# A change to a kernel

A Trainium2 kernel in raw Bass. Each change is traced through the code before it is run; then its result is given, and at the end why.

## The inputs

From the reference program:

~~~python
D_MODEL = 2048
BATCH = 1
SEQ = 256
DEPTH = 2
N_A_LAYERS = DEPTH // 2
N_B_LAYERS = DEPTH - N_A_LAYERS
RWKV_HEAD = 64
RWKV_HEADS = D_MODEL // RWKV_HEAD
D_DECAY_LORA = max(32, int(round(1.8 * D_MODEL ** 0.5 / 32)) * 32)
D_AAA_LORA = max(32, int(round(1.8 * D_MODEL ** 0.5 / 32)) * 32)
D_GATE_LORA = max(32, int(round(0.6 * D_MODEL ** 0.8 / 32)) * 32)
GN_EPS = 64e-5
MOBA_HEAD_DIM = 128
MOBA_HEADS = D_MODEL // MOBA_HEAD_DIM
MOBA_BLOCK = 256
MOBA_TOPK = 3
MOBA_Q_CHUNK = 32
NEG = -1e30
D_FF = ((8 * D_MODEL // 3 + 255) // 256) * 256
ALPHA = (2 * DEPTH) ** 0.25
BETA = (8 * DEPTH) ** -0.25
LN_EPS = 1e-5
kernel_name = "yoco_rwkv7_moba_deepnorm"
_drawn_inputs = setup_inputs
def setup_inputs(seed: int = 0) -> dict:
    key = jax.random.key(seed)
    ks = iter(jax.random.split(key, 40))
    f32 = jnp.float32
    D, F, H, N = D_MODEL, D_FF, RWKV_HEADS, RWKV_HEAD
    A, Bn = N_A_LAYERS, N_B_LAYERS
    HD = MOBA_HEADS * MOBA_HEAD_DIM
    def dense(shape, fan_in, scale=1.0):
        return jax.random.normal(next(ks), shape, f32) * (scale * fan_in ** -0.5)
    def noise(shape, s):
        return jax.random.normal(next(ks), shape, f32) * s
    ratio = jnp.arange(D, dtype=f32) / (D - 1)
    w0_base = -6.0 + 5.0 * ratio ** 0.85 + 0.5
    return {
        "x": jax.random.normal(next(ks), (BATCH, SEQ, D), f32),
        "a_mix": jax.random.uniform(next(ks), (A, 6, D), f32, 0.1, 0.9),
        "a_w_r": dense((A, D, D), D),
        "a_w_k": dense((A, D, D), D),
        "a_w_v": dense((A, D, D), D),
        "a_w_o": dense((A, D, D), D, BETA),
        "a_w0": w0_base[None, :] + noise((A, D), 0.1),
        "a_w1": dense((A, D, D_DECAY_LORA), D, 0.1),
        "a_w2": dense((A, D_DECAY_LORA, D), D_DECAY_LORA, 0.1),
        "a_a0": noise((A, D), 0.1),
        "a_a1": dense((A, D, D_AAA_LORA), D, 0.1),
        "a_a2": dense((A, D_AAA_LORA, D), D_AAA_LORA, 0.1),
        "a_g1": dense((A, D, D_GATE_LORA), D),
        "a_g2": dense((A, D_GATE_LORA, D), D_GATE_LORA),
        "a_k_k": 0.85 + noise((A, D), 0.02),
        "a_k_a": 1.0 + noise((A, D), 0.02),
        "a_r_k": -0.04 + noise((A, H, N), 0.02),
        "a_lnx_w": 1.0 + noise((A, D), 0.02),
        "a_lnx_b": noise((A, D), 0.02),
        "kv_w_k": dense((D, HD), D),
        "kv_w_v": dense((D, HD), D),
        "b_w_q": dense((Bn, D, HD), D),
        "b_w_o": dense((Bn, HD, D), HD, BETA),
        "ffn_w_gate": dense((DEPTH, D, F), D),
        "ffn_w_up": dense((DEPTH, D, F), D),
        "ffn_w_down": dense((DEPTH, F, D), F, BETA),
        "ln1_w": 1.0 + noise((DEPTH, D), 0.02),
        "ln1_b": noise((DEPTH, D), 0.02),
        "ln2_w": 1.0 + noise((DEPTH, D), 0.02),
        "ln2_b": noise((DEPTH, D), 0.02),
    }
def setup_inputs(seed=0):
    import zlib
    import numpy as np
    out = dict(_drawn_inputs(seed))
    spreads = {}
    factors = {'a_w1': 8.0,
     'a_w2': 8.0,
     'a_a0': 5.771,
     'a_a1': 8.0,
     'a_a2': 8.0,
     'a_k_k': 8.0,
     'a_k_a': 8.0,
     'a_r_k': 7.811,
     'a_lnx_w': 8.0,
     'a_lnx_b': 8.0}
    for name, (base, spread) in spreads.items():
        noise = np.random.default_rng([zlib.crc32(name.encode()), seed]).standard_normal(out[name].shape)
        drawn = base * np.exp(spread * noise) if base else spread * noise
        out[name] = __import__('jax').numpy.asarray(drawn.astype(out[name].dtype))
    for name, factor in factors.items():
        out[name] = (out[name] * factor).astype(out[name].dtype)
    return out
~~~

## The kernel

This version passes the check below. Parts that the changes do not touch are left out, as marked.

~~~python
from contextlib import ExitStack
import numpy as np
import concourse.bass as bass
from concourse import mybir
F32 = mybir.dt.float32
F32R = mybir.dt.float32r
ALU = mybir.AluOpType
ACT = mybir.ActivationFunctionType
AX = mybir.AxisListType
P = 128
D = 2048
T = 256
TT = T // P
KT = D // P
NB = 512
NJ = D // NB
FF = 5632
FT = FF // P
# ... lines 19 to 24 stand in the diff
LG = 256
HD = 64
CHUNK = 64
PAIRS = D // P
GROUPS = PAIRS // 2
LEVELS = 6
HEADS = 16
DEPTH = 2
ALPHA = float((2 * DEPTH) ** 0.25)
LN_EPS = 1e-5
# ... lines 35 to 63 left out
PH = {}
# ... lines 65 to 68 left out
    PH[_name] = (_c, _j)
    _c += _jobs * _per
    _j += _jobs
CHUNKS = _c
class Count:
    def __init__(self, sem):
        self.sem, self.base, self.n = sem, 0, 0
    def up(self, ins):
# ... lines 77 to 81 left out
        self.start, self.per = self.n, per
# ... lines 83 to 87 left out
def trunk(nc, x, rows, rwkv_rows, lora, w, consts, ln_rows, y):
    with ExitStack() as ctx:
        def sem(name):
            return ctx.enter_context(nc.semaphore(name))
        def sb(name, shape, dt=F32, stack=ctx):
            return stack.enter_context(nc.sbuf_tensor(name, shape, dt))
        raw = sb("raw", [P, RING, KC, NB])
        with ExitStack() as early:
            rec2 = sb("rec2", [P, 8192], stack=early)
        whi = sb("whi", [P, RING, KC, NB], F32R)
        wlo = sb("wlo", [P, RING, KC, NB], F32R)
        ident = sb("ident", [P, P])
        mixT = sb("mixT", [P, 6 * KT])
        lnT = sb("lnT", [P, 2 * 2 * 2 * KT])
        stats = sb("stats", [P, TT, NJ, 6])
        mv = sb("mv", [P, TT, 2])
# ... lines 104 to 109 stand in the diff
        with ExitStack() as early:
            a2t = sb("a2t", [P, 8192], stack=early)
        ahi = sb("ahi", [P, KT, T], F32R)
        alo = sb("alo", [P, KT, T], F32R)
        with ExitStack() as early:
            big = sb("big", [P, 124 * 256], stack=early)
        common = sb("common", [P, 36 * 256])
        hThi = sb("hThi", [P, FT, T], F32R)
        hTlo = sb("hTlo", [P, FT, T], F32R)
        ps = ctx.enter_context(nc.psum_tensor("ps", [P, 8, NB], F32))
        def carve(base, at, *shape):
            n = int(np.prod(shape))
            v = base[:, at:at + n]
            if len(shape) == 1:
                return v
            names = "abcd"[:len(shape)]
            return v.rearrange(f"p ({' '.join(names)}) -> p {' '.join(names)}", **{q: n for q, n in zip(names[:-1], shape[:-1])})
        KB = 256
# ... lines 128 to 133 left out
        R_ = carve(big, 40 * KB, TT, D)
        V_ = carve(big, 56 * KB, TT, D)
# ... lines 136 to 173 left out
        XS = tmp("big", 4 * CHUNK)
        y_sq, par = tmp("mix", TT, 2 * P), tmp("mix", 2, 2 * P)
        KN_ = carve(big, 88 * KB, TT, D)
        bsum = sb("bsum", [P, TT, 2 * PAIRS])
        npar = [carve(big, (104 + 6 * n) * KB, 3, NB) for n in range(2)]
# ... lines 179 to 187 stand in the diff
        stg = [carve(big, (88 + 6 * n) * KB, 3, TT, 2 * P) for n in range(2)]
        QKT = [carve(big, (100 + 4 * n) * KB, 2, 4 * P) for n in range(2)]
        Sm = [carve(big, (108 + 3 * n) * KB, 2, 3 * P) for n in range(2)]
        PT = [carve(big, (114 + 3 * n) * KB, 2, 3 * P) for n in range(2)]
        asm = [sb(f"asm{n}", [P, 3, 2, 2]) for n in range(2)]
        cap = carve(big, 120 * KB, 3 * P)
        raw_landed = [sem(f"raw_landed{s}") for s in range(RING)]
        hi_done, split_done, chunk_used = sem("hi_done"), sem("split_done"), sem("chunk_used")
        bank_free = [sem("bank_free0"), sem("bank_free1")]
        x_in = [sem(f"x_in{b}") for b in range(NJ)]
        rows_in, g1_in, wa1_in, wa2_in, id_in = (sem(n) for n in ("rows_in", "g1_in", "wa1_in", "wa2_in", "id_in"))
        xt_made, xt_copied, xx_done, rows_made = (
            sem(n) for n in ("xt_made", "xt_copied", "xx_done", "rows_made"))
        lmix_done, lora1_made, lora1_copied, ones_set, lora2_made, lora2_copied = (
            sem(n) for n in ("lmix_done", "lora1_made", "lora1_copied", "ones_set", "lora2_made", "lora2_copied"))
        mix_done, mixhi_done, act_ready = sem("mix_done"), sem("mixhi_done"), sem("act_ready")
        dve_step = sem("dve_step")
        masks_in, g2_in, h0_in, wb_in, cap_in = (sem(n) for n in ("masks_in", "g2_in", "h0_in", "wb_in", "cap_in"))
        cum_made, cum_read, decay_done, nat_done = (sem(n) for n in ("cum_made", "cum_read", "decay_done", "nat_done"))
        ix_set, iz_made, iz_set, ixt_made, ixt_set, first_set, moved = (
            sem(n) for n in ("ix_set", "iz_made", "iz_set", "ixt_made", "ixt_set", "first_set", "moved"))
        y_centred, y_squared = sem("y_centred"), sem("y_squared")
        names = ("tr_made arT_set bkT_set g_made g_set av_made av_set uhw_made uhw_set "
                 "post_made s_made s_set y_made y_set")
        lq = [{n: sem(f"lane{s}_{n}") for n in names.split()} for s in range(2)]
        par_in, zz_done, idle_set, y_normed, pool_step = (sem(n) for n in ("par_in", "zz_done", "idle_set", "y_normed", "pool_step"))
        npar_in, sq_asked, sq_done = [sem("npar_in0"), sem("npar_in1")], sem("sq_asked"), sem("sq_done")
# ... lines 215 to 220 stand in the diff
        al = [{n: sem(f"heads{s}_{n}") for n in anames.split()} for s in range(2)]
        y_out = sem("y_out")
        block = ctx.enter_context(nc.Block())
        @block.sync
        def _(sp):
            def chunk(c, s, src):
                if not isinstance(c, int) or c >= RING:
                    sp.wait_ge(split_done, c - (RING - 1))
                sp.dma_start(raw[:, s], src.rearrange("(k p) n -> p k n", p=P)).then_inc(raw_landed[s], 16)
            def stream(c0, mats, kt, col):
                for n, m in enumerate(mats):
# ... lines 232 to 238 stand in the diff
                        for b in range(2):
# ... lines 240 to 249 stand in the diff
            blocks(PH["proj"][0] + NJ * CJ, [w["r"]], KT, NJ)
            blocks(PH["proj"][0] + 2 * NJ * CJ, [w["v"]], KT, NJ)
# ... lines 252 to 270 stand in the diff
            nc.gpsimd.memset(idle[:], 0.0).then_inc(idle_set, 1)
            pool.wait_ge(idle_set, 1)
            def wait_aside(k, ready, value):
                pool.wait_ge(ready, value)
                nc.gpsimd.tensor_tensor(idle[:, k:k + 1], idle[:, 0:1], idle[:, 0:1], ALU.mult)
            nc.gpsimd.dma_start(ident[:], consts[:, C_ID:C_ID + P]).then_inc(id_in, 16)
            for b in range(NJ):
                cs = slice(b * NB, (b + 1) * NB)
                nc.gpsimd.dma_start(xn[:, :, cs], xv[:, :, cs]).then_inc(x_in[b], 16)
# ... lines 280 to 285 left out
            for dst, m, bias in ((w2, "w2", "w0"), (a2, "a2", "a0")):
                nc.gpsimd.dma_start(dst[0:LR], lora[m]).then_inc(wa2_in, 16)
                nc.gpsimd.dma_start(dst[LR:LR + 1], lora[bias]).then_inc(wa2_in, 16)
# ... lines 289 to 299 left out
            def then(k, ins):
                pstep.up(ins)
                wait_aside(k, pool_step, pstep.now())
            def naturals(g):
                cs = slice(g * 2 * P, (g + 1) * 2 * P)
# ... lines 305 to 314 left out
            def finish(i):
                cs = slice(i * 2 * P, (i + 1) * 2 * P)
                yv, vv = R_[:, :, cs], V_[:, :, cs].rearrange("p t (h i) -> p t h i", i=HD)
# ... lines 318 to 340 left out
            lnw = lambda n: ln_rows[n // 2, n % 2].partition_broadcast(P)
            def load_wb(n, ready, value):
                pool.wait_ge(ready, value)
                nc.gpsimd.dma_start(wb, lnw(n)).then_inc(wb_in, 16)
# ... lines 345 to 347 left out
            def stage(i, s, which):
                cs = bass.ds(i * (4 * P) + 2 * s * P, 2 * P)
                if which == "qk":
                    nc.gpsimd.tensor_copy(stg[s][:, 0], Qn[:, :, cs])
                    nc.gpsimd.tensor_copy(stg[s][:, 1], Kn[:, :, cs]).then_inc(al[s]["qk_staged"], 1)
                else:
                    nc.gpsimd.tensor_copy(stg[s][:, 2], Vn[:, :, cs]).then_inc(al[s]["v_staged"], 1)
            q0 = PH["kvq"][1] + 2 * NJ
            pool.wait_ge(bank_free[0], q0 // 2 + 2)
            pool.wait_ge(bank_free[1], q0 // 2 + 1)
            for which in ("qk", "v"):
                for s in range(2):
                    stage(0, s, which)
            with pool.Fori(0, HEADS // 4 - 1) as i:
                for n, (which, used) in enumerate((("qk", "qk_tr"), ("v", "o_made"))):
                    for s in range(2):
# ... lines 364 to 370 stand in the diff
        def _(pe):
            mm, tr = nc.tensor.matmul, nc.tensor.transpose
            def chunk(c, ch, parity, kt, hi, lo):
                s = (ch + (CF * parity if kt == FT else 0)) % RING
                pe.wait_ge(split_done, c + (ch + 1))
                for k2 in range(KC):
                    k = ch * KC + k2
                    for t in range(TT):
                        o, tok = ps[:, 2 * parity + t, :], slice(t * P, (t + 1) * P)
                        mm(o, hi[:, k, tok], whi[:, s, k2, :], start=(k == 0), stop=False)
                        mm(o, hi[:, k, tok], wlo[:, s, k2, :], start=False, stop=False)
                        last = mm(o, lo[:, k, tok], whi[:, s, k2, :], start=False, stop=(k == kt - 1))
                last.then_inc(chunk_used, 1)
            def job(c, u, parity, kt, hi, lo):
# ... lines 385 to 390 stand in the diff
                    for k2 in range(KC):
                        for t in range(TT):
                            k = g * KC + k2
                            last = tr(ps[:, 4 + g % 4, k2 * T + t * P:k2 * T + (t + 1) * P], src[:, t, k * P:(k + 1) * P], ident[:])
                    last.then_inc(made, 1)
                if src is not None:
                    for g in range(4):
                        transposes(g)
                pe.wait_ge(bank_free[0], u + 1)
                for ch in range(CJ):
                    pe.wait_ge(ready, ready0 + ch + 1)
                    chunk(c, ch, 0, KT, ahi, alo)
                    if src is not None and ch + 4 < CJ:
                        transposes(ch + 4)
            def jobs(c0, j0, n, kt, hi, lo):
                per = kt // KC
                with pe.Fori(0, n // 2) as i:
                    for b in range(2):
                        job(i * (2 * per) + (c0 + b * per), i + j0 // 2, b, kt, hi, lo)
            pe.wait_ge(id_in, 16)
            for g in range(KT // KC):
                pe.wait_ge(x_in[g * KC * P // NB], 16)
# ... lines 413 to 458 left out
            def decays(g):
                cs = slice(g * 2 * P, (g + 1) * 2 * P)
# ... lines 461 to 633 left out
            for n in range(NJ):
                for t in range(TT):
                    for k in range(2):
                        last = mm(ps[:, 2 * n + t, :], hg[:, k, t * P:(t + 1) * P], g2[:, k, n * NB:(n + 1) * NB], start=(k == 0), stop=(k == 1))
                last.then_inc(gate_made, 1)
# ... lines 639 to 649 stand in the diff
                u0 = layer * FB
                def h_transposes(i):
                    pe.wait_ge(bank_free[1], i + (j0 // 2 + 2 - u0))
                    for f in range(4):
                        for t in range(TT):
                            last = tr(ps[:, 4 + f // 2, (f % 2) * T + t * P:(f % 2) * T + (t + 1) * P], gtmp[:, t, f * P:(f + 1) * P], ident[:])
                    last.then_inc(h_tr, 1)
                normed_job(2 * layer, f"up{layer}")
                with pe.Fori(0, FB - 1) as i:
                    job(i * (2 * CJ) + (c0 + 2 * CJ), i + (j0 // 2 + 1), 0, KT, ahi, alo)
                    h_transposes(i + u0)
                    job(i * (2 * CJ) + (c0 + 3 * CJ), i + (j0 // 2 + 1), 1, KT, ahi, alo)
# ... lines 662 to 668 stand in the diff
            for b in range(2):
                pe.wait_ge(bank_free[b], PH["ao"][1] // 2 + 1)
            pe.wait_ge(cap_in, 16)
            with pe.Fori(0, HEADS // 4) as i:
                one = i + 1
# ... lines 674 to 692 left out
                for q, b, st, qkt, sm, pt in lane:
                    pe.wait_ge(q["pt_set"], one)
                    pe.wait_ge(q["v_staged"], one)
                    for h in range(2):
                        v = st[:, 2, :, h * P:(h + 1) * P]
                        mm(ps[:, b + 2 + h, 0:T], v[:, 0], pt[:, h, 0:2 * P], start=True, stop=False, skip_group_check=True)
                        last = mm(ps[:, b + 2 + h, P:T], v[:, 1], pt[:, h, 2 * P:3 * P], start=False, stop=True, skip_group_check=True)
# ... lines 700 to 706 stand in the diff
            A = nc.scalar.activation
            def split_hi(c, u, n):
                for ch in range(n):
                    s = ch % RING
                    act.wait_ge(raw_landed[s], (u + ch // RING + 1) * 16)
                    if not isinstance(c, int) or c + ch >= RING:
                        act.wait_ge(chunk_used, c + (ch - RING + 1))
                    nc.scalar.copy(whi[:, s], raw[:, s]).then_inc(hi_done, 1)
            for g in range(KT // KC):
                act.wait_ge(xt_made, g + 1)
                nc.scalar.copy(xT[:, g * KC:(g + 1) * KC, 1:T + 1], ps[:, 4 + g % 4, :].rearrange("p (k t) -> p k t", k=KC)).then_inc(xt_copied, 1)
            act.wait_ge(rows_made, 2)
            nc.scalar.copy(mixT[:], ps[:, 0, 0:6 * KT]).then_inc(bank_free[0], 1)
            nc.scalar.copy(lnT[:], ps[:, 2, 0:P]).then_inc(bank_free[1], 1)
            split_hi(0, 0, RING)
            act.wait_ge(lora1_made, 1)
            A(hw[0:LR], ps[0:LR, 4, 0:T], ACT.Tanh).then_inc(lora1_copied, 1)
            act.wait_ge(lora1_made, 2)
            nc.scalar.copy(ha[0:LR], ps[0:LR, 5, 0:T]).then_inc(lora1_copied, 1)
            act.wait_ge(lora1_made, 3)
            for m in range(2):
                A(hg[:, m], ps[:, 6 + m, 0:T], ACT.Sigmoid).then_inc(lora1_copied, 1)
# ... lines 729 to 768 left out
            def turned(g):
                for a, q in enumerate(lq):
                    act.wait_ge(q["tr_made"], g + 1)
                    nc.scalar.copy(RI[g % 2][:, a, :, 0:2].rearrange("p j n c -> p n j c"),
                                   ps[:, 4 + 2 * a].rearrange("p (n j c) -> p n j c", n=2, j=4)).then_inc(q["arT_set"], 1)
                    if g:
                        act.wait_ge(q["g_made"], g)
                    nc.scalar.copy(BK[:, a], ps[:, 5 + 2 * a].rearrange("p (n t c) -> p n t c", n=2, t=TT)).then_inc(q["bkT_set"], 1)
# ... lines 777 to 836 left out
            split_hi(PH["wo"][0], PH["wo"][0] // RING, RING)
            squares(GROUPS - 2)
            outputs(GROUPS - 1)
            squares(GROUPS - 1)
# ... lines 841 to 866 stand in the diff
                def hidden_hi(i, f0):
                    act.wait_ge(h_tr, i + 1)
                    A(hThi[:, f0, :], ps[:, 4:6, :].rearrange("p a (k t) -> p (a k) t", k=2), ACT.Copy).then_inc(hhi_done, 1)
                split_hi(c0 + RING, c0 // RING + 1, CJ)
                act.wait_ge(chunk_used, c0 + CJ)
                A(gtmp, ps[:, 0:2, :], ACT.Silu).then_inc(bank_free[0], 1)
                split_hi(c0 + RING + CJ, c0 // RING + 1 + CJ // RING, CJ)
                act.wait_ge(h_done, (1 if layer == 0 else 3) * TT)
                with act.Fori(0, FB - 1) as i:
                    c = i * (2 * CJ) + (c0 + 2 * CJ)
                    u = i * (2 * CJ // RING) + (c0 + 2 * CJ) // RING
                    split_hi(c + RING, u + 1, CJ)
                    act.wait_ge(h_tr, i + (u0 + 1))
                    act.wait_ge(chunk_used, c + CJ)
                    A(gtmp, ps[:, 0:2, :], ACT.Silu).then_inc(bank_free[0], 1)
# ... lines 882 to 892 stand in the diff
                if b == 0:
                    act.wait_ge(h_done, 2 * TT)
                act.wait_ge(chunk_used, c + (b + 1) * CJ)
                nc.scalar.copy(Kn[:, :, b * NB:(b + 1) * NB], ps[:, 2 * b:2 * b + 2, :]).then_inc(bank_free[b], 1)
# ... lines 897 to 899 left out
            act.wait_ge(bank_free[0], PH["ao"][1] // 2 + 1)
            act.wait_ge(bank_free[1], PH["ao"][1] // 2 + 1)
            with act.Fori(0, HEADS // 4) as i:
# ... lines 903 to 911 left out
                for s, q in enumerate(al):
                    act.wait_ge(q["pt_made"], one)
                    nc.scalar.copy(PT[s], ps[:, 4 * s:4 * s + 2, 0:3 * P]).then_inc(q["pt_set"], 1)
                for s, q in enumerate(al):
# ... lines 916 to 922 stand in the diff
            V = nc.vector
            step = Count(dve_step)
            def then(ins):
                step.up(ins)
                dve.wait_ge(dve_step, step.now())
            def rsqrt_seed(dst, src, t):
                I32 = mybir.dt.int32
# ... lines 930 to 935 left out
            def rsqrt(dst, src, t):
                rsqrt_seed(dst, src, t)
                for _ in range(3):
                    newton(dst, src, t)
            def split_lo(c, n, s0=0):
                for ch in range(n):
                    s = (s0 + ch) % RING
                    dve.wait_ge(hi_done, c + (ch + 1))
                    V.tensor_tensor(wlo[:, s], raw[:, s], whi[:, s].bitcast(F32), ALU.subtract).then_inc(split_done, 1)
# ... lines 945 to 963 left out
            def mix_split(n, m):
                for g in range(KT // KC):
# ... lines 966 to 969 left out
                    for k2 in range(KC):
                        ins = mixed(mtmp[:, g % 2, k2], m, g * KC + k2)
# ... lines 972 to 979 left out
            def quiet(c0, n, kt=KT, last=False):
                per = kt // KC
# ... lines 982 to 987 left out
            def normalise(n, part):
                cs = slice(n * NB, (n + 1) * NB)
# ... lines 990 to 1021 left out
            def bcast_row(v):
                return v.unsqueeze(1).broadcast_to([P, TT, v.shape[-1]])
# ... lines 1024 to 1076 left out
            def group_norm(i, part):
                cs = slice(i * 2 * P, (i + 1) * 2 * P)
                yv = R_[:, :, cs]
# ... lines 1080 to 1112 left out
            for s in range(GROUPS):
                more = s + 1 < GROUPS
                def norm(part):
                    if s >= 2:
                        group_norm(s - 2, part)
# ... lines 1118 to 1158 left out
            for n in range(NJ):
                dve.wait_ge(gate_made, n + 1)
                c = slice(n * NB, (n + 1) * NB)
                V.tensor_tensor(R_[:, :, c], R_[:, :, c], ps[:, 2 * n:2 * n + 2, :], ALU.mult).then_inc(gated, 1)
            for g in range(KT // KC):
# ... lines 1164 to 1178 stand in the diff
                    cs = slice(b * NB, (b + 1) * NB)
                    V.scalar_tensor_tensor(out=Zn[:, :, cs], in0=H[:, :, cs], scalar=ALPHA, in1=ps[:, 2 * (b % 2):2 * (b % 2) + 2, :],
# ... lines 1181 to 1214 stand in the diff
                def multiply(c_end, up_seen):
                    dve.wait_ge(bank_free[0], up_seen)
                    dve.wait_ge(chunk_used, c_end)
                    V.tensor_tensor(gtmp, gtmp, ps[:, 2:4, :], ALU.mult).then_inc(bank_free[1], 1)
                def hidden_lo(i, f0):
                    dve.wait_ge(hhi_done, i + 1)
# ... lines 1221 to 1227 stand in the diff
                    split_lo(c + RING, CJ)
                    hidden_lo(i + u0, bass.ds(i * 4, 4))
                    split_lo(c + (RING + CJ), CJ)
# ... lines 1231 to 1242 stand in the diff
            dve.wait_ge(cap_in, 16)
            with dve.Fori(0, HEADS // 4) as i:
                step.enter(i, 2 * 3)
                one = i + 1
# ... lines 1247 to 1249 left out
                for s, q in enumerate(al):
# ... lines 1251 to 1255 left out
                    V.tensor_scalar(mx, mx, NEG / SCALE, -SCALE, ALU.max, ALU.mult).then_inc(q["nm_set"], 1)
                for s, q in enumerate(al):
# ... lines 1258 to 1261 left out
                    V.tensor_tensor(sm[:, :, P:3 * P], sm[:, :, P:3 * P], rs[:, 1].unsqueeze(2).broadcast_to([P, 2, 2 * P]),
                                    ALU.mult).then_inc(q["p_normed"], 1)
                for s, q in enumerate(al):
                    dve.wait_ge(q["ohi_set"], one)
                    hs = bass.ds(i * 4 + 2 * s, 2)
# ... lines 1267 to 1281 stand in the diff
    from concourse.bass_utils import run_bass_kernel_spmd as run
    nc = bacc.Bacc("TRN2", target_bir_lowering=False, num_devices=1)
    arrays = {}
    def give(name, a):
# ... lines 1286 to 1302 left out
~~~

## The check

Each version is built for the chip and then run in the instruction-level simulator with its race detector on. The run must end, and the outputs must be finite and agree with the reference within bounds. A version can fail by a data race, a semaphore race, a deadlock, NaN or inf, wrong values, a read of memory that it has not written, or a refusal by the build. The simulator fills memory that was never written with NaN and refuses most reads of bytes that still belong to an earlier tile.

## Change 1, to the kernel above

~~~diff
--- before.py
+++ after.py
@@ -19,6 +19,7 @@
 FB = FF // NB
 KC = 2
 RING = 4
+PLAIN = 3
 CJ = KT // KC
 CF = FT // KC
 LR = 96
@@ -104,6 +105,7 @@
         var = sb("var", [P, TT])
         rstd = sb("rstd", [P, TT])
         small = sb("small", [P, 32])
+        half_var = sb("half_var", [P, TT])
         gsm = sb("gsm", [P, 5, 8])
         nsmall = sb("nsmall", [P, 48])
         idle = sb("idle", [P, 10])
@@ -179,9 +181,10 @@
         ntmp = carve(big, 36 * KB, TT, NB)
         H = carve(common, 0, TT, D)
         Zn = carve(common, 16 * KB, TT, D)
-        ltmp = carve(common, 32 * KB, 2, KC, T)
+        hF = carve(a2t, KT * T, KT, T)
         gtmp = carve(common, 32 * KB, TT, NB)
         wb = carve(big, 40 * KB, 2, D)
+        wb_last = carve(a2t, 0, 2, D)
         Kn = carve(big, 40 * KB, TT, D)
         Vn = carve(big, 56 * KB, TT, D)
         Qn = carve(big, 72 * KB, TT, D)
@@ -215,6 +218,7 @@
         nk_done = sem("nk_done")
         gate_made, gated = sem("gate_made"), sem("gated")
         z_tr, z_tr_done = sem("z_tr"), sem("z_tr_done")
+        tile_done = sem("tile_done")
         xhat_done, ln_tr, ln_aff, ln_hi, h_done = (sem(n) for n in ("xhat_done", "ln_tr", "ln_aff", "ln_hi", "h_done"))
         h_tr, hhi_done, hlo_done = (sem(n) for n in ("h_tr", "hhi_done", "hlo_done"))
         anames = "qk_staged v_staged qk_tr qkt_set s_made nm_set p_set p_normed pt_made pt_set o_made ohi_set olo_set"
@@ -232,7 +236,12 @@
                     for j in range(kt // KC):
                         c = n * (kt // KC) + j
                         chunk(c0 + c, c % RING, m[j * KC * P:(j + 1) * KC * P, col])
-            def blocks(c0, mats, kt, n):
+            def stream_first(c0, m):
+                for ch in range(CJ):
+                    if RING <= ch < RING + PLAIN:
+                        sp.wait_ge(chunk_used, c0 + ch - RING + 1)
+                    chunk(c0 + ch, ch % RING, m[ch * KC * P:(ch + 1) * KC * P, 0:NB])
+            def blocks(c0, mats, kt, n, n0=0):
                 per = len(mats) * kt // KC
                 if per % RING:
                     with sp.Fori(0, n // 2) as i:
@@ -240,10 +249,10 @@
                             for j in range(kt // KC):
                                 c = b * (kt // KC) + j
                                 chunk(i * (2 * per) + (c0 + c), c % RING,
-                                      mats[0][j * KC * P:(j + 1) * KC * P, bass.ds(i * (2 * NB) + b * NB, NB)])
+                                      mats[0][j * KC * P:(j + 1) * KC * P, bass.ds(i * (2 * NB) + (n0 + b) * NB, NB)])
                 else:
                     with sp.Fori(0, n) as i:
-                        stream(i * per + c0, mats, kt, bass.ds(i * NB, NB))
+                        stream(i * per + c0, mats, kt, bass.ds(i * NB + n0 * NB, NB))
             stream(0, [w["k"]], KT, slice(0, NB))
             for b in range(1, NJ):
                 stream(b * CJ, [w["k"]], KT, slice(b * NB, (b + 1) * NB))
@@ -252,19 +261,26 @@
             for q in lq:
                 sp.wait_ge(q["y_set"], GROUPS - 2)
             blocks(PH["wo"][0], [w["o"]], KT, NJ)
-            blocks(PH["up0"][0], [w["gate"][0], w["up"][0]], KT, FB)
+            stream_first(PH["up0"][0], w["gate"][0])
+            stream(PH["up0"][0] + CJ, [w["up"][0]], KT, slice(0, NB))
+            blocks(PH["up0"][0] + 2 * CJ, [w["gate"][0], w["up"][0]], KT, FB - 1, 1)
             blocks(PH["down0"][0], [w["down"][0]], FT, NJ)
-            for n, m in enumerate(("kv_k", "kv_v", "q")):
-                blocks(PH["kvq"][0] + n * NJ * CJ, [w[m]], KT, NJ)
+            stream_first(PH["kvq"][0], w["kv_k"])
+            blocks(PH["kvq"][0] + CJ, [w["kv_k"]], KT, NJ - 1, 1)
+            for n, m in enumerate(("kv_v", "q")):
+                blocks(PH["kvq"][0] + (n + 1) * NJ * CJ, [w[m]], KT, NJ)
             blocks(PH["ao"][0], [w["ao"]], KT, NJ)
-            blocks(PH["up1"][0], [w["gate"][1], w["up"][1]], KT, FB)
+            stream_first(PH["up1"][0], w["gate"][1])
+            stream(PH["up1"][0] + CJ, [w["up"][1]], KT, slice(0, NB))
+            blocks(PH["up1"][0] + 2 * CJ, [w["gate"][1], w["up"][1]], KT, FB - 1, 1)
             blocks(PH["down1"][0], [w["down"][1]], FT, NJ)
             yv = y[0].rearrange("(t p) d -> p t d", p=P)
-            for b in range(NJ):
-                cs = slice(b * NB, (b + 1) * NB)
-                sp.wait_ge(h_done, 3 * TT + b + 1)
-                sp.dma_start(yv[:, :, cs], H[:, :, cs]).then_inc(y_out, 16)
-            sp.wait_ge(y_out, 16 * NJ)
+            for t in range(TT):
+                for b in range(NJ):
+                    cs = slice(b * NB, (b + 1) * NB)
+                    sp.wait_ge(h_done, 3 * TT + t * NJ + b + 1)
+                    sp.dma_start(yv[:, t, cs], H[:, t, cs]).then_inc(y_out, 16)
+            sp.wait_ge(y_out, 16 * TT * NJ)
         @block.gpsimd
         def _(pool):
             xv = x[0].rearrange("(t p) d -> p t d", p=P)
@@ -364,7 +380,8 @@
                         wait_aside(5 + 2 * n + s, al[s][used], i + 1)
                         stage(i + 1, s, which)
             load_wb(2, al[1]["v_staged"], HEADS // 4)
-            load_wb(3, chunk_used, CHUNKS)
+            pool.wait_ge(chunk_used, PH["down1"][0])
+            nc.gpsimd.dma_start(wb_last, lnw(3)).then_inc(wb_in, 16)
         def half(n):
             return slice(n * CHUNK, (n + 1) * CHUNK)
         @block.tensor
@@ -385,6 +402,29 @@
                 pe.wait_ge(bank_free[parity], u + 1)
                 for ch in range(kt // KC):
                     chunk(c, ch, parity, kt, hi, lo)
+            def last_job(c, u, kt, hi, lo):
+                per = kt // KC
+                pe.wait_ge(bank_free[1], u + 1)
+                for ch in range(per - RING):
+                    chunk(c, ch, 1, kt, hi, lo)
+                for t in range(TT):
+                    tok = slice(t * P, (t + 1) * P)
+                    for ch in range(per - RING, per):
+                        s = (ch + (CF if kt == FT else 0)) % RING
+                        if t == 0:
+                            pe.wait_ge(split_done, c + ch + 1)
+                        for k2 in range(KC):
+                            k = ch * KC + k2
+                            mm(ps[:, 2 + t, :], hi[:, k, tok], whi[:, s, k2, :], start=False, stop=False)
+                            mm(ps[:, 2 + t, :], hi[:, k, tok], wlo[:, s, k2, :], start=False, stop=False)
+                            last = mm(ps[:, 2 + t, :], lo[:, k, tok], whi[:, s, k2, :], start=False, stop=(k == kt - 1))
+                        if t == 1:
+                            last.then_inc(chunk_used, 1)
+                    if t == 0:
+                        last.then_inc(tile_done, 1)
+            def last_two(c, j, kt, hi, lo):
+                job(c, j // 2, 0, kt, hi, lo)
+                last_job(c + kt // KC, j // 2, kt, hi, lo)
             def first_job(c, u, ready, ready0, src=None, made=None, src_ready=None):
                 def transposes(g):
                     src_ready(g)
@@ -639,11 +679,41 @@
             c, j = PH["wo"]
             first_job(c, j // 2, z_tr_done, 0, R_, z_tr, lambda g: pe.wait_ge(gated, NJ if g > 1 else NJ - 1))
             job(c + CJ, j // 2, 1, KT, ahi, alo)
-            jobs(c + 2 * CJ, j + 2, NJ - 2, KT, ahi, alo)
+            last_two(c + 2 * CJ, j + 2, KT, ahi, alo)
             def normed_job(n, name):
                 c, j = PH[name]
-                first_job(c, j // 2, ln_hi, n * (KT // KC), Zn, ln_tr,
-                          lambda g: pe.wait_ge(xhat_done, n * NJ + g // (NJ // 2) + 1))
+                def turned(t, b):
+                    pe.wait_ge(xhat_done, (n * TT + t) * NJ + b + 1)
+                    if t:
+                        pe.wait_ge(ln_aff, n * TT * NJ + b + 1)
+                    for k2 in range(4):
+                        k = 4 * b + k2
+                        last = tr(ps[:, 4 + b, k2 * P:(k2 + 1) * P], Zn[:, t, k * P:(k + 1) * P], ident[:])
+                    last.then_inc(ln_tr, 1)
+                def plain(t, ch):
+                    tok = slice(t * P, (t + 1) * P)
+                    pe.wait_ge(ln_aff, (n * TT + t) * NJ + ch // 2 + 1)
+                    pe.wait_ge(raw_landed[ch], (c // RING + 1) * 16)
+                    for k2 in range(KC):
+                        k = ch * KC + k2
+                        last = mm(ps[:, t, :], hF[:, k, tok], raw[:, ch, k2, :], start=(k == 0), stop=False)
+                        if t and k2 == 0:
+                            last.then_inc(split_done, 1)
+                    if t:
+                        last.then_inc(chunk_used, 1)
+                for b in range(NJ):
+                    turned(0, b)
+                pe.wait_ge(bank_free[0], j // 2 + 1)
+                for ch in range(PLAIN):
+                    plain(0, ch)
+                for b in range(NJ):
+                    turned(1, b)
+                for ch in range(PLAIN):
+                    plain(1, ch)
+                for ch in range(PLAIN, CJ):
+                    pe.wait_ge(ln_hi, n * CJ + ch - PLAIN + 1)
+                    chunk(c, ch, 0, KT, ahi, alo)
+                pe.wait_ge(ln_hi, (n + 1) * CJ)
                 job(c + CJ, j // 2, 1, KT, ahi, alo)
             def ffn(layer):
                 c0, j0 = PH[f"up{layer}"]
@@ -662,7 +732,9 @@
                     pe.wait_ge(hlo_done, i + (u0 + 1))
                 h_transposes(u0 + FB - 1)
                 pe.wait_ge(hlo_done, u0 + FB)
-                jobs(*PH[f"down{layer}"], NJ, FT, hThi, hTlo)
+                c, j = PH[f"down{layer}"]
+                jobs(c, j, NJ - 2, FT, hThi, hTlo)
+                last_two(c + 2 * CF, j + 2, FT, hThi, hTlo)
             ffn(0)
             normed_job(1, "kvq")
             jobs(PH["kvq"][0] + 2 * CJ, PH["kvq"][1] + 2, 10, KT, ahi, alo)
@@ -700,7 +772,9 @@
                     last.then_inc(q["o_made"], 1)
             for q in al:
                 pe.wait_ge(q["olo_set"], HEADS // 4)
-            jobs(*PH["ao"], NJ, KT, ahi, alo)
+            c, j = PH["ao"]
+            jobs(c, j, NJ - 2, KT, ahi, alo)
+            last_two(c + 2 * CJ, j + 2, KT, ahi, alo)
             ffn(1)
         @block.scalar
         def _(act):
@@ -841,26 +915,29 @@
             for g in range(KT // KC):
                 act.wait_ge(z_tr, g + 1)
                 nc.scalar.copy(ahi[:, g * KC:(g + 1) * KC], ps[:, 4 + g % 4, :].rearrange("p (k t) -> p k t", k=KC)).then_inc(mixhi_done, 1)
-            def quiet_jobs(c0, n, kt, last=False):
+            def quiet_jobs(c0, n, kt):
                 per = kt // KC
-                rounds = n // 2 - (1 if last else 0)
-                if rounds:
-                    with act.Fori(0, rounds) as i:
-                        split_hi(i * (2 * per) + (c0 + RING), i * (2 * per // RING) + (c0 + RING) // RING, 2 * per)
-                if last:
-                    c = c0 + rounds * 2 * per + RING
-                    split_hi(c, c // RING, 2 * per - RING)
-            def norm_affine(n):
-                for g in range(KT // KC):
-                    act.wait_ge(ln_tr, n * (KT // KC) + g + 1)
-                    if g >= 2 or n:
-                        act.wait_ge(ln_hi, n * (KT // KC) + g - 1)
-                    for k2 in range(KC):
-                        k = g * KC + k2
-                        ins = A(ltmp[:, g % 2, k2], ps[:, 4 + g % 4, k2 * T:(k2 + 1) * T], ACT.Identity,
-                                scale=lnT[:, (n * 2) * KT + k:(n * 2) * KT + k + 1],
-                                bias=lnT[:, (n * 2 + 1) * KT + k:(n * 2 + 1) * KT + k + 1])
-                    ins.then_inc(ln_aff, 1)
+                with act.Fori(0, n // 2 - 1) as i:
+                    split_hi(i * (2 * per) + (c0 + RING), i * (2 * per // RING) + (c0 + RING) // RING, 2 * per)
+                c = c0 + (n - 2) * per + RING
+                split_hi(c, c // RING, 2 * per - RING)
+            def norm_affine(n, c0):
+                def affine(t):
+                    for b in range(NJ):
+                        act.wait_ge(ln_tr, (n * TT + t) * NJ + b + 1)
+                        for k2 in range(4):
+                            k = 4 * b + k2
+                            ins = A(hF[:, k, t * P:(t + 1) * P], ps[:, 4 + b, k2 * P:(k2 + 1) * P], ACT.Identity,
+                                    scale=lnT[:, (n * 2) * KT + k:(n * 2) * KT + k + 1],
+                                    bias=lnT[:, (n * 2 + 1) * KT + k:(n * 2 + 1) * KT + k + 1])
+                            if t == 0 and k < PLAIN:
+                                ins.then_inc(hi_done, 1)
+                        ins.then_inc(ln_aff, 1)
+                affine(0)
+                act.wait_ge(raw_landed[PLAIN], (c0 // RING + 1) * 16)
+                act.wait_ge(chunk_used, c0 + PLAIN - RING + 1)
+                nc.scalar.copy(whi[:, PLAIN], raw[:, PLAIN]).then_inc(hi_done, 1)
+                affine(1)
             def ffn(layer):
                 c0, _ = PH[f"up{layer}"]
                 u0 = layer * FB
@@ -882,11 +959,11 @@
                     hidden_hi(i + u0, bass.ds(i * 4, 4))
                     split_hi(c + (RING + CJ), u + (1 + CJ // RING), CJ)
                 hidden_hi(u0 + FB - 1, slice((FB - 1) * 4, FB * 4))
-                quiet_jobs(PH[f"down{layer}"][0], NJ, FT, last=(layer == 1))
+                quiet_jobs(PH[f"down{layer}"][0], NJ, FT)
             quiet_jobs(PH["wo"][0], NJ, KT)
-            norm_affine(0)
+            norm_affine(0, PH["up0"][0])
             ffn(0)
-            norm_affine(1)
+            norm_affine(1, PH["kvq"][0])
             c = PH["kvq"][0]
             for b in range(2):
                 split_hi(c + RING + b * CJ, (c + RING + b * CJ) // RING, CJ)
@@ -916,7 +993,7 @@
                     act.wait_ge(q["o_made"], one)
                     A(ahi[:, bass.ds(i * 4 + 2 * s, 2), :], ps[:, 4 * s + 2:4 * s + 4, 0:T], ACT.Copy).then_inc(q["ohi_set"], 1)
             quiet_jobs(PH["ao"][0], NJ, KT)
-            norm_affine(2)
+            norm_affine(2, PH["up1"][0])
             ffn(1)
         @block.vector
         def _(dve):
@@ -1164,15 +1241,16 @@
                 dve.wait_ge(mixhi_done, 3 * (KT // KC) + g + 1)
                 V.tensor_tensor(alo[:, g * KC:(g + 1) * KC], ps[:, 4 + g % 4, :].rearrange("p (k t) -> p k t", k=KC),
                                 ahi[:, g * KC:(g + 1) * KC].bitcast(F32), ALU.subtract).then_inc(z_tr_done, 1)
-            def residual(c0, kt, n, last=False):
+            def residual(c0, kt, n):
                 per = kt // KC
                 for b in range(NJ):
-                    left = per if not (last and b == NJ - 1) else per - RING
                     first = c0 + b * per + RING
-                    for ch in range(left):
+                    for ch in range(per if b < NJ - 1 else per - RING):
                         s = (first + ch) % RING
                         dve.wait_ge(hi_done, first + ch + 1)
                         V.tensor_tensor(wlo[:, s], raw[:, s], whi[:, s].bitcast(F32), ALU.subtract).then_inc(split_done, 1)
+                    if b == NJ - 1:
+                        break
                     dve.wait_ge(chunk_used, c0 + (b + 1) * per)
                     if b == 0 and n == 0:
                         dve.wait_ge(h0_in, 16)
@@ -1181,34 +1259,66 @@
                                            op0=ALU.mult, op1=ALU.add).then_inc(bank_free[b % 2], 1)
                     dve.wait_ge(bank_free[b % 2], (c_jobs[n] + b) // 2 + 2)
                     for t in range(TT):
-                        ins = V.bn_stats(stats[:, t, b, :], Zn[:, t, cs])
-                then(ins)
+                        V.bn_stats(stats[:, t, b, :], Zn[:, t, cs])
+            def last_block(c0, kt, n, t):
+                cs = slice((NJ - 1) * NB, NJ * NB)
+                if t == 0:
+                    dve.wait_ge(tile_done, n + 1)
+                else:
+                    dve.wait_ge(chunk_used, c0 + NJ * kt // KC)
+                ins = V.scalar_tensor_tensor(out=Zn[:, t, cs], in0=H[:, t, cs], scalar=ALPHA, in1=ps[:, 2 + t, :], op0=ALU.mult, op1=ALU.add)
+                if t == 0:
+                    then(ins)
+                else:
+                    ins.then_inc(bank_free[1], 1)
+                    dve.wait_ge(bank_free[1], (c_jobs[n] + NJ - 1) // 2 + 2)
+                then(V.bn_stats(stats[:, t, NJ - 1, :], Zn[:, t, cs]))
+                then(V.bn_aggr(mv[:, t, :], stats[:, t]))
+                I32 = mybir.dt.int32
+                x, hx, y0, q = (m[:, t:t + 1] for m in (var, half_var, rstd, small))
+                V.tensor_scalar(hx, mv[:, t, 1:2], LN_EPS, -0.5, ALU.add, ALU.mult)
+                then(V.tensor_scalar(x, mv[:, t, 1:2], LN_EPS, None, ALU.add))
+                then(V.tensor_scalar(q.bitcast(I32), x.bitcast(I32), 1, None, ALU.logical_shift_right))
+                then(V.tensor_scalar(y0.bitcast(I32), q.bitcast(I32), -1.0, float(0x5F3759DF), ALU.mult, ALU.add))
+                for _ in range(3):
+                    then(V.tensor_scalar(q, y0, y0, hx, ALU.mult, ALU.mult))
+                    then(V.scalar_tensor_tensor(out=y0, in0=q, scalar=1.5, in1=y0, op0=ALU.add, op1=ALU.mult))
+            def centred(t, b):
+                cs = slice(b * NB, (b + 1) * NB)
+                V.tensor_scalar(Zn[:, t, cs], Zn[:, t, cs], mv[:, t, 0:1], rstd[:, t:t + 1], ALU.subtract, ALU.mult).then_inc(xhat_done, 1)
+            def split_act(n, g):
+                dve.wait_ge(ln_aff, (n * TT + 1) * NJ + g // 2 + 1)
+                k = slice(g * KC, (g + 1) * KC)
+                then(V.tensor_copy(ahi[:, k], hF[:, k]))
+                V.tensor_tensor(alo[:, k], hF[:, k], ahi[:, k].bitcast(F32), ALU.subtract).then_inc(ln_hi, 1)
+            def norm(n, c_prev, kt, c0):
                 for t in range(TT):
-                    then(V.bn_aggr(mv[:, t, :], stats[:, t]))
-                then(V.tensor_scalar(var[:], mv[:, :, 1], LN_EPS, None, ALU.add))
-                rsqrt(rstd[:], var[:], small[:, 8:8 + TT])
-                for b in range(NJ):
-                    cs = slice(b * NB, (b + 1) * NB)
-                    for t in range(TT):
-                        ins = V.tensor_scalar(Zn[:, t, cs], Zn[:, t, cs], mv[:, t, 0:1], rstd[:, t:t + 1], ALU.subtract, ALU.mult)
-                    ins.then_inc(xhat_done, 1)
+                    last_block(c_prev, kt, n, t)
+                    for b in range(NJ):
+                        centred(t, b)
+                split_act(n, PLAIN)
+                split_lo(c0 + PLAIN, 1, PLAIN)
+                for g in range(PLAIN + 1, CJ):
+                    split_act(n, g)
+                split_lo(c0 + RING, 1)
+                dve.wait_ge(chunk_used, c0 + PLAIN)
+                for g in range(PLAIN):
+                    split_act(n, g)
             c_jobs = [PH["wo"][1], PH["down0"][1], PH["ao"][1], PH["down1"][1]]
-            def norm_split(n):
-                for g in range(KT // KC):
-                    dve.wait_ge(ln_aff, n * (KT // KC) + g + 1)
-                    k = slice(g * KC, (g + 1) * KC)
-                    then(V.tensor_copy(ahi[:, k], ltmp[:, g % 2]))
-                    V.tensor_tensor(alo[:, k], ltmp[:, g % 2], ahi[:, k].bitcast(F32), ALU.subtract).then_inc(ln_hi, 1)
-            def natural(n, t):
-                dve.wait_ge(wb_in, (n + 1) * 16)
-                dve.wait_ge(xhat_done, (n + 1) * NJ)
-                then(V.tensor_tensor(H[:, t], Zn[:, t], wb[:, 0], ALU.mult))
-                V.tensor_tensor(H[:, t], H[:, t], wb[:, 1], ALU.add).then_inc(h_done, 1)
+            def natural(n, t, j):
+                if j == 0:
+                    dve.wait_ge(wb_in, (n + 1) * 16)
+                    then(V.tensor_tensor(H[:, t], Zn[:, t], wb[:, 0], ALU.mult))
+                else:
+                    V.tensor_tensor(H[:, t], H[:, t], wb[:, 1], ALU.add).then_inc(h_done, 1)
             def natural_and_split(n, c0):
+                c = c0 + RING + 1
                 for t in range(TT):
-                    split_lo(c0 + RING + 2 * t, 2, 2 * t % RING)
-                    natural(n, t)
-                split_lo(c0 + RING + 2 * TT, CJ - 2 * TT, 2 * TT % RING)
+                    for j in range(2):
+                        split_lo(c, 2, c % RING)
+                        natural(n, t, j)
+                        c += 2
+                split_lo(c, c0 + RING + 2 * CJ - c, c % RING)
             def ffn(layer):
                 c0, j0 = PH[f"up{layer}"]
                 u0 = layer * FB
@@ -1221,7 +1331,6 @@
                     V.tensor_tensor(hTlo[:, f0, :], ps[:, 4:6, :].rearrange("p a (k t) -> p (a k) t", k=2),
                                     hThi[:, f0, :].bitcast(F32), ALU.subtract).then_inc(hlo_done, 1)
                 natural_and_split(2 * layer, c0)
-                split_lo(c0 + RING + CJ, CJ)
                 with dve.Fori(0, FB - 1) as i:
                     c = i * (2 * CJ) + (c0 + 2 * CJ)
                     multiply(c, i + (j0 // 2 + 2))
@@ -1231,12 +1340,11 @@
                 multiply(c0 + FB * 2 * CJ, j0 // 2 + FB + 1)
                 hidden_lo(u0 + FB - 1, slice((FB - 1) * 4, FB * 4))
             residual(PH["wo"][0], KT, 0)
-            norm_split(0)
+            norm(0, PH["wo"][0], KT, PH["up0"][0])
             ffn(0)
             residual(PH["down0"][0], FT, 1)
-            norm_split(1)
+            norm(1, PH["down0"][0], FT, PH["kvq"][0])
             natural_and_split(1, PH["kvq"][0])
-            split_lo(PH["kvq"][0] + RING + CJ, CJ)
             quiet(PH["kvq"][0] + 2 * CJ, 10)
             dve.wait_ge(bank_free[0], PH["ao"][1] // 2 + 1)
             dve.wait_ge(bank_free[1], PH["ao"][1] // 2 + 1)
@@ -1267,15 +1375,21 @@
                     V.tensor_tensor(alo[:, hs, :], ps[:, 4 * s + 2:4 * s + 4, 0:T], ahi[:, hs, :].bitcast(F32), ALU.subtract).then_inc(q["olo_set"], 1)
                 step.leave(HEADS // 4)
             residual(PH["ao"][0], KT, 2)
-            norm_split(2)
+            norm(2, PH["ao"][0], KT, PH["up1"][0])
             ffn(1)
-            residual(PH["down1"][0], FT, 3, last=True)
+            residual(PH["down1"][0], FT, 3)
             dve.wait_ge(wb_in, 4 * 16)
-            for b in range(NJ):
-                cs = slice(b * NB, (b + 1) * NB)
-                dve.wait_ge(xhat_done, 3 * NJ + b + 1)
-                then(V.tensor_tensor(H[:, :, cs], Zn[:, :, cs], bcast_row(wb[:, 0, cs]), ALU.mult))
-                V.tensor_tensor(H[:, :, cs], H[:, :, cs], bcast_row(wb[:, 1, cs]), ALU.add).then_inc(h_done, 1)
+            for t in range(TT):
+                last_block(PH["down1"][0], FT, 3, t)
+                for b in range(NJ):
+                    cs = slice(b * NB, (b + 1) * NB)
+                    V.scalar_tensor_tensor(out=Zn[:, t, cs], in0=Zn[:, t, cs], scalar=mv[:, t, 0:1], in1=wb_last[:, 0, cs],
+                                           op0=ALU.subtract, op1=ALU.mult).then_inc(xhat_done, 1)
+                for b in range(NJ):
+                    cs = slice(b * NB, (b + 1) * NB)
+                    dve.wait_ge(xhat_done, (3 * TT + t) * NJ + b + 1)
+                    V.scalar_tensor_tensor(out=H[:, t, cs], in0=Zn[:, t, cs], scalar=rstd[:, t:t + 1], in1=wb_last[:, 1, cs],
+                                           op0=ALU.mult, op1=ALU.add).then_inc(h_done, 1)
 _OUT = ((1, T, D), "float32")
 def kernel(**inputs):
     import concourse.bacc as bacc
~~~

### Trace

1. The diff in order.
- `PLAIN = 3`, `half_var` [P, 2], new view `hF` on `a2t` words 4096..8191, new view `wb_last` on `a2t` words 0..4095, `ltmp` gone, semaphore `tile_done` added.
- SP: `stream_first` for up0, kvq, up1; `blocks` gains `n0`; the output goes out in 8 pieces.
- Pool: the last weight rows go to `wb_last` after `chunk_used >= PH["down1"][0]`.
- PE: `last_job` and `last_two` finish bank 2 before bank 3; `normed_job` has `turned` and `plain`, and PE now increments `split_done`.
- ACT: `quiet_jobs` stops before the next phase's first four chunks; `norm_affine` writes `hF` and increments `hi_done`.
- DVE: `residual` breaks before its last evacuation; `last_block`, `centred`, `split_act`, `norm`, a reordered `natural_and_split`, and a fused final norm.

2. Space and aliases. `a2t` is 8192 words and its stack closes before `ahi` and `alo` (4096 words each) are allocated. So `wb_last` lies on `ahi` and `hF` lies exactly on `alo`. `half_var` adds 8 bytes before padding; the full sum cannot be formed, but growth is tiny.

3. Does `hF` overwrite `alo` too early? `affine(0)` waits `ln_tr`, incremented by a transpose issued after every matmul of the preceding phase. The Trainium skill's TensorE page says matmuls complete in program order, so all `alo` reads are over.

4. Does `split_act` destroy `hF` under `plain`? It writes `alo[:, k]`, the bytes of `hF[:, k]`. `plain` reads k = 0..5. `norm` splits g = 3..7 first (k = 6..15), then has `dve.wait_ge(chunk_used, c0 + PLAIN)`, reached only after `plain(1, 2)`, then g = 0..2. The subtraction is in place on identical addresses after `then` on the `ahi` copy. Closed by that wait.

5. Counts for n = 0: `turned(0, b)` waits `xhat_done >= b + 1`; `turned(1, b)` waits `4 + b + 1` and `ln_aff >= b + 1`, which frees bank 4 + b. `affine(t)` yields `ln_aff` 1..8. `split_act(0, 3)` waits 4 + 1 + 1 = 6 and g = 7 waits 8. For n = 2 the bases are 16. PE waits `ln_hi` 1..5 for ch 3..7 in DVE's order, then 8 before the second job. Consistent.

6. `hi_done`: k = 0, 1, 2 at t = 0 give three increments, k = 3 gives `ln_aff`, and the copy of slot 3 gives the fourth. `split_lo(c0 + 3, 1, 3)` waits `c0 + 4`, chunk 4 waits `c0 + 5`. `quiet_jobs(c0, 4, 16)` covers c0+4..c0+19 in one round, then 12 more to c0+31; KT and FT both stop before the next phase. DVE's `residual` handles 8+8+8+4 = 28 chunks, matching.

7. Slot reuse. SP's chunk 4 reloads `raw[:, 0]`, which `plain(1, 0)` reads. `stream_first` waits `chunk_used >= c0 + 1`, and that increment is on the second k2 matmul. Chunks 5 and 6 likewise. Chunk 7 waits `split_done >= c0 + 4`, and slot 3 is not read plainly by PE. `whi[:, 3]` is rewritten after `chunk_used >= c0`.

8. Is `split_done` ambiguous, with PE and DVE both incrementing? DVE's chunk-3 increment is not ordered with PE's three. SP's waits at c0+1, c0+2, c0+3 each follow `chunk_used` of the same number, so the PE increment is already in. At c0+4 SP knows all three PE increments; the fourth is then DVE's chunk 3.

9. PE's own wait for ch 3 is `split_done >= c0 + 4`. DVE may also have done chunk 4, which needs only `chunk_used >= c0 + 1`. The value could then consist of PE 0 and 1 plus DVE 3 and 4, with PE's third increment still in flight. That increment belongs to an earlier matmul of the same in-order engine, and DVE 3 precedes DVE 4, so chunk 3's `wlo` is ready in either case. Chunk 5 and later on DVE come after `chunk_used >= c0 + 3`, so c0+5 has one composition. No data hazard follows, though this wait is the closest to the semaphore rule.

10. `last_job`: the first per − 4 chunks run as before; the last four stay resident in four slots while t = 0 then t = 1 run. For FT, ch = 18 gives slot (18 + 22) % 4 = 0, as in `chunk`. ACT's refill of the last four needs only earlier `chunk_used`. `tile_done` reaches n + 1 after bank 2 is complete; DVE reads bank 2 while PE writes bank 3, different banks as the skill's PSUM page demands. t = 1 waits `chunk_used` at c0+32 or c0+88. `bank_free[1]` rises once, after both tiles.

11. PSUM groups in `plain`: k = 0 has `start=True` on banks 0 and 1, later matmuls and `chunk` (k >= 6) have it false. `turned` touches banks 4..7 only. Both `hF` and `raw` are F32 operands of 128 × 128 and 128 × 512.

12. `last_block` arithmetic: `hx` = −0.5(var + eps), q = y0·y0·hx, y0 = (q + 1.5)·y0, which is Newton's step; each dependent step has `then`. The earlier `bn_stats` results are covered by a later DVE completion on its FIFO queue. `half_var` is written before its first read.

13. The `xhat_done` wait removed from `natural`: every `split_act` waits for an `ln_aff` of t = 1, and g = 7's depends through ACT and PE on `xhat_done` at its last value. So `Zn` is complete. The chunk walk is c0+5..c0+12 in pairs, then 7 more to c0+19, with slots `c % RING`.

14. SP columns: `stream_first` takes block 0; `blocks(..., FB - 1, 1)` begins at column NB, with 176 chunks in total. kvq: 8 + 24 + 64 = 96. Order of chunks matches PE's.

15. `wb_last`: the DMA follows all up1 matmuls, the last readers of `ahi`; down1 reads `hThi` and `hTlo`. DVE waits `wb_in >= 64`. The final formula is ((z − mean)·w)·rstd + b, with `xhat_done` from 24 upward and `h_done` 6 + 4t + b + 1 on both sides. SP waits 128 for `y_out`. The conditions of the first two `load_wb` calls stand in left-out lines.

16. Cycle check: PE's `plain(1)` needs only ACT's `affine(1)`, which needs `turned(1)`, which needs DVE's tile 1, which needs the prior job. DVE's chunk 4 needs SP after `plain(1, 0)` and ACT after `affine(1)`. No cycle appears.

17. Weighing: the riskiest new access is the in-place `alo` write over `hF`, closed by `chunk_used >= c0 + PLAIN`. The remaining doubt is the shared `split_done` in step 9, a possible B or C report rather than a certain one. The forecast is that the version passes.

Verdict before the run: it passes the check (chance of passing: 70 in 100).

### Result

The version failed with a semaphore race.

~~~text
SemaphoreRace: DVE (I-15173) increments semaphore 105:split_done from 132 to 133 and is not ordered after PE (I-6993)'s wait for it >= 132, which can be met by PE (I-6985) (incremented it to 130), PE (I-6989) (incremented it to 131) and also by PE (I-6985) (incremented it to 130) and this update: on hardware the wait may pass after either.
~~~

## Trying a fix

Step 9 describes this case: PE's wait for `split_done` >= 132 (c0 = 128), the `PLAIN` increments to 130 and 131, and DVE's 133 for chunk 4. Being harmless to data does not settle the count. Chunk 4's increment must follow all three PE increments, without delaying chunk 3's.

~~~diff
--- before.py
+++ after.py
@@ -1301,6 +1301,6 @@
                 for g in range(PLAIN + 1, CJ):
                     split_act(n, g)
+                dve.wait_ge(chunk_used, c0 + PLAIN)
                 split_lo(c0 + RING, 1)
-                dve.wait_ge(chunk_used, c0 + PLAIN)
                 for g in range(PLAIN):
                     split_act(n, g)
~~~

The third `chunk_used` increment follows all three `split_done` increments of PE, and DVE's chunk 3 precedes chunk 4 on its own engine. So chunk 4's increment comes after everything the wait counted, for each of the three norms. No count changes. PE's plain products need nothing from chunk 4, so the earlier wait closes no cycle. A later fault that the race report hid remains the main risk, since much of the change had not yet run. Chance of passing: 77 in 100.

The patched version deadlocked.

~~~text
DeadlockException: Deadlock detected!
simulate(): machine quiescent with 49 timeline(s) still parked — deadlock:
  core 0 I-12767: parked on SemWait { wait: SyncWait { sync_type: semaphore, id: 197, ant_name: Some("h_done"), wait_mode: sem_ge_imm, wait_value: Some(4), wait_reg: None }, receive_overhead_ns: 4 }
  core 0 I-15626: parked on SemWait { wait: SyncWait { sync_type: semaphore, id: 104, ant_name: Some("hi_done"), wait_mode: sem_ge_imm, wait_value: Some(405), wait_reg: None }, receive_overhead_ns: 7 }
  core 0 I-15627: parked on DeviceAcquire { device: Engine { engine: DVE, component: WAIT_STAGE }, role: OTHER, parts: DeviceParts { mask: 65535, mode: 0 } }
  core 0 I-15629: parked on DeviceAcquire { device: Engine { engine: DVE, component: WAIT_STAGE }, role: OTHER, parts: DeviceParts { mask: 65535, mode: 0 } }
[cut]
~~~

### A second try, on top of the first

The first race is gone: the run went past it into the kvq phase, and a deadlock that the race hid now shows. The message is cut after four of 49 entries. For kvq c0 = 128 + 176 + 88 = 392. ACT splits chunks c0+4 to c0+11, bringing `hi_done` to 404, then waits `h_done` >= `2 * TT` = 4. In `natural_and_split`, `split_lo(c, 2, c % RING)` takes c0+5 to c0+12 in four pairs, so DVE waits `hi_done` >= 405 before the last `natural` raises `h_done` to 4. Each waits for the other. The changed pairing caused it. The last `natural` must precede chunk c0+12 on DVE. One chunk per step does this; the ACT wait must stay, since `Kn` shares bytes with `wb`.

~~~diff
--- before.py
+++ after.py
@@ -1316,7 +1316,7 @@
                 for t in range(TT):
                     for j in range(2):
-                        split_lo(c, 2, c % RING)
+                        split_lo(c, 1, c % RING)
                         natural(n, t, j)
-                        c += 2
+                        c += 1
                 split_lo(c, c0 + RING + 2 * CJ - c, c % RING)
             def ffn(layer):
~~~

The four steps now split c0+5 to c0+8, so `h_done` reaches 4 with `hi_done` at 401, which ACT passes before its wait. The closing `split_lo` computes its count from `c` and takes the eleven chunks c0+9 to c0+19, so the totals stay. ACT in `ffn` waits only after c0+19 and is unaffected. The first `natural` still follows chunk c0+5. The third norm and the final output remain unproved, as do left-out `load_wb` conditions. Chance of passing: 77 in 100.

The patched version passed the check.

The run confirms both patches together: the race and the deadlock are gone, for all three norms, though the patched version was not run on a chip and the pairing was not tested without the moved wait. The moved wait cures the race and gives up the overlap of chunk 4's low split with PE's later plain products. One chunk per step cures the deadlock; ACT's split and wait stay unchanged. One sentence of the second try needs mending: in `ffn` it is only ACT's `h_done` wait that comes after chunk c0+19. ACT also waits for `chunk_used` >= `c0 + CJ` after chunk c0+11, and that wait needs DVE's splits only up to c0+7.

## Why change 1 failed

By the message's rule, a wait on a count must not be open to different sets of increments. An increment it did not count is safe when ordered after the wait or after the increments that the wait counted. Before the change DVE alone raised `split_done`, in its own order.

Only the checker objects to the first fault. Any four of the five increments that can be in include chunk 3's, since the Trainium skill's PSUM page calls VectorE's queue strict FIFO and waited `split_act` steps lie between. In the other set that the message names, the missing increment is PE's third, which stands for a chunk with no `wlo`, read by earlier PE matmuls. Moving the wait therefore gives the count one meaning and quiets the check; the move itself protects no data.

The second fault is a real cycle: an engine must not need, before it signals, work that the waiting engine does only after that signal. Before the change the pairs began at c0+4 and each `natural` took a whole tile, so the last one followed chunk c0+7, inside the eight chunks that ACT splits before its `h_done` wait.

The trace in hindsight. Step 9 found the composition that the message reports, then closed with "No data hazard follows", and step 17 lowered it to "a possible B or C report rather than a certain one". The assumption was that a semaphore race needs damaged data behind it. The check lists a semaphore race as a failure of its own, beside a data race and wrong values. The printed lines already settled the order: DVE's `split_lo(c0 + RING, 1)` stood before `dve.wait_ge(chunk_used, c0 + PLAIN)`. The patched version swaps the two.

Step 8's treatment of SP holds, because `chunk_used` puts PE's increments before SP's waits; PE's own wait has no such guard.

Step 13 had the walk "c0+5..c0+12 in pairs", but did not set it beside ACT's `split_hi` and its wait for `2 * TT` in kvq. Step 16's "No cycle appears" followed only the norm itself and missed the deadlock.

Step 6's "28 chunks" is the KT case only; with FT it is 22 + 22 + 22 + 18 = 84.

To carry over. When a change lets a second engine increment a counting semaphore, list for each wait which sets of increments can reach its value. An increment outside a set is safe when it is ordered after the wait or after that set, and a wait whose value is already reached by increments ordered before it, as SP's here, is not open. Otherwise more than one set fails this check even where the data stays safe. When it also shifts an interleaving, recount how far each engine gets before each wait on the other.
